# A change to a kernel

A Trainium2 kernel in raw Bass. Each change is traced through the code before it is run; then its result is given, and at the end why.

## The inputs

From the reference program:

~~~python
D_MODEL = 1024
BATCH = 1
SEQ = 512
DEPTH = 2
N_HEADS = 16
HEAD_DIM = 64
A_HEADS = 8
B_HEADS = 8
MOBA_BLOCK = 256
MOBA_TOPK = 3
MOBA_Q_CHUNK = 64
IDX_HEADS = 16
IDX_DIM = 64
DSA_TOPK_MAX = 256
DSA_Q_CHUNK = 128
DILATED_PATTERNS = ((128, 1), (512, 4), (2048, 16))
REL_BUCKETS = 32
REL_MAX_DIST = 128
D_FF = 2816
CONV_WIDTH = 3
RMS_EPS = 1e-6
DEPTH_2 = 1
CTX_LEN = 256
GRID_W = 64
BRANCH_WIDTH = 512
N_BRANCH = 3
A_KV_HEADS = 2
WINDOW = 128
B_KV_HEADS = 2
C_HEADS = 4
C_DK = 128
C_DV = 128
CHUNK = 64
BLOCK = 128
CONV_W = 3
ROPE_THETA = 10000.0
AXIS_ROPE_DIM = HEAD_DIM // 2
N_MOD = 6
EPS = 1e-6
NEG_BIG = -1e30
PROJ_SIZES = (A_HEADS * HEAD_DIM, A_KV_HEADS * HEAD_DIM, A_KV_HEADS * HEAD_DIM,
              B_HEADS * HEAD_DIM, B_KV_HEADS * HEAD_DIM, B_KV_HEADS * HEAD_DIM,
              C_HEADS * C_DK, C_HEADS * C_DK, C_HEADS * C_DK, C_HEADS * C_DV, C_HEADS * C_DV,
              N_BRANCH * D_MODEL)
PROJ_WIDTH = sum(PROJ_SIZES)
def setup_inputs(seed=0):
    out = dict(first_inputs(seed))
    for name, value in second_inputs(seed + 1).items():
        if name != "x":
            out[name + "_2"] = value
    return out
def setup_inputs(seed=0):
    import zlib
    import numpy as np
    out = dict(_drawn_inputs(seed))
    spreads = {}
    factors = {'idx_k_norm': 4.696,
     'attn_norm': 2.96,
     'final_norm': 2.809,
     'ctx_2': 4.4,
     'b_mod_2': 2.826,
     'norm_mix_2': 7.284,
     'norm_ffn_2': 9.971,
     'sink_a_2': 8.0,
     'qn_b_2': 8.0,
     'kn_b_2': 8.0,
     'gn_c_2': 8.0,
     'b_dw_2': 23.633}
    for name, (base, spread) in spreads.items():
        noise = np.random.default_rng([zlib.crc32(name.encode()), seed]).standard_normal(out[name].shape)
        drawn = base * np.exp(spread * noise) if base else spread * noise
        out[name] = jnp.asarray(drawn.astype(out[name].dtype))
    for name, factor in factors.items():
        out[name] = (out[name] * factor).astype(out[name].dtype)
    return out
~~~

## The kernel

This version passes the check below. Parts that the changes do not touch are left out, as marked.

~~~python
import math
from contextlib import ExitStack
import numpy as np
import concourse.bass as bass
from concourse import mybir
F = mybir.dt.float32
R = mybir.dt.float32r
U8 = mybir.dt.uint8
ALU = mybir.AluOpType
ACT = mybir.ActivationFunctionType
AX = mybir.AxisListType
S = 512
D = 1024
KD = 8
# ... lines 15 to 23 left out
N_SLOT = HALF * 128
# ... lines 25 to 83 left out
    def up(self, step, by=1):
        self.n += by
        self.value[step] = self.n
        return self.sem, by
    def at(self, step):
        return self.sem, 0 if self.counting else self.value[step]
# ... lines 90 to 97 left out
        self.do, self.seen = do, {}
    def wait_ge(self, sem, value):
        if self.seen.get(id(sem), 0) < value:
            self.do.wait_ge(sem, value)
            self.seen[id(sem)] = value
# ... lines 103 to 106 left out
def build_in(nc, t, out, ctx):
    signals = []
    def signal(name):
        signals.append(Signal(ctx.enter_context(nc.semaphore(name))))
        return signals[-1]
    def several(name, n):
        return [signal(f"{name}{i}") for i in range(n)]
# ... lines 114 to 136 left out
    XT = sb("XT", [128, KD, S])
    hH = sb("hH", [128, KD, S], R)
    hL = sb("hL", [128, KD, S], R)
    NR, NH = 3, 3
    ring_at = top[0]
    rawb = [sb(f"raw{i}", [128, N_SLOT]) for i in range(NR)]
# ... lines 143 to 190 left out
    ctxT = sb("ctxT", [128, KD, CTX], at=ctx_at)
# ... lines 192 to 201 left out
    hcH = sb("hcH", [128, KD, CTX], R, at=hc_at)
    hcL = sb("hcL", [128, KD, CTX], R, at=hc_at + 8192)
# ... lines 204 to 216 left out
    SP = sb("SP", [128, 2, 2, 769])
# ... lines 218 to 232 left out
    kdT = [sb(f"kdT{d}", [128, 5, 128]) for d in range(2)]
    kd1 = sb("kd1", [128, 640])
    f6 = sb("f6", [128, 2, 4])
    assert top[0] <= hc_at
    top[0] = hc_at + 16384
    t6_0 = sb("t6_0", [128, 768])
    PS = sb("PS", [128, 1536 + 128], at=top[0])
    top[0] += 6144
    t6 = [t6_0, sb("t6_1", [128, 768])]
    kcc = sb("kcc", [128, 1536 + 128], at=top[0])
    top[0] += 6144
    kd = [sb("kd0", [128, 640]), kd1]
    qts.append(sb("qt1", [128, S]))
    hf_pair = sb("hf_pair", [128, 2, S], at=hf_at)
    X = [hf_pair] + [sb(f"X{i}", [128, 2, S]) for i in (1, 2)]
    scT = in_blocks(ssum[:, :])
    sq_pair = sb("sq_pair", [128, 2, S], at=sq_at)
    st8 = [sb(f"st{i}", [128, 3, 128], at=tails[i]) for i in range(3)]
    lmask = sb("lmask", [128, 8, 128], U8, at=tails[5])
    vr = [sb(f"vr{i}", [128, 3, 128], at=tails[6 + i]) for i in range(2)]
    yHs = [sb(f"yH{i}", [128, 4, S], R, at=x) for i, x in enumerate((hc_at, mark3, mark4))]
    yL = sb("yL", [128, 12, S], R, at=mark1)
    acc1 = sb("acc1", [128, S], at=mark3 + 8192)
    assert mark3 + 8192 + 2048 <= mark4
    hcG = sb("hcG", [128, 4, S], at=hc_at + 8192)
    top[0] = hc_at + 16384
    mH = sb("mH", [128, KD, S], R)
    mLs = [sb(f"mL{k}", [128, S], R) for k in range(7)] + [sb("mL7", [128, S], R, at=hc_at + 8192)]
    gt, tmp = sq, hf
    accs = [ssum[:], acc1[:], XT[:, 0, :], XT[:, 1, :], ssum[:], acc1[:], hcG[:, 1, :], hcG[:, 2, :]]
    def yH(c):
        return yHs[c // 4][:, c % 4, :]
    def gate_at(n):
        return XT[:, n, :] if n < 7 else XT[:, 7, :] if n == 11 else hcG[:, n - 7, :]
    def state(d, c):
        n_ = 4 * d + c
        return st8[n_ // 3][:, n_ % 3, :]
    def mask(m):
        return lmask[:, m:m + 1, :].to_broadcast([128, 4, 128])
    def pair_of(x, m, a, step):
        b_ = LEVELS[m]
        both = x[:, a:a + 2 * step].rearrange("p (u m) -> p u m", u=2)[:, :, 0:S]
        return both.rearrange("p u (n r) -> p u n r", r=2 * b_)[:, :, :, 0:b_]
    def lower_upper(x, m):
        return pair_of(x, m, 0, 768 + LEVELS[m])
    def upper_lower(x, m):
        return pair_of(x, m, LEVELS[m], 768 - LEVELS[m])
    def middle(m):
        b_ = LEVELS[m]
        both = PS[:, b_ - 1:b_ - 1 + 2 * 769].rearrange("p (u m) -> p u m", u=2)[:, :, 0:S:2 * b_]
        return both.unsqueeze(3).to_broadcast([128, 2, S // (2 * b_), b_])
    def halves(x, m):
        return x.rearrange("p (n u j) -> p u n j", u=2, j=LEVELS[m])
    def x_at(h, m):
        return X[(8 * h + m) % 3]
    def prefix(d, a, b):
        return PS[:, 768 * d + a:768 * d + b]
    def key(d, a, b):
        return kcc[:, 768 * d + a:768 * d + b]
    def C(name, a=0, b=None):
        lo, hi = CN[name]
        return cn[:, lo + a:(hi if b is None else lo + b)]
    def M(name, a=0, b=None):
# ... lines 296 to 308 stand in the diff
    rs_ln, rs_s, hf_s, hh_s, hs_s, hl_v, hl_p = (
        signal(x) for x in ("rs_ln", "rs_s", "hf_s", "hh_s", "hs_s", "hl_v", "hl_p"))
    tab, tab_v = signal("tab"), signal("tab_v")
    ik_sq, ik_mm, ik_ln, ik_rs, ik_k, ik_h, ik_l, ik_t, ik_w = (
        signal(x) for x in ("ik_sq", "ik_mm", "ik_ln", "ik_rs", "ik_k", "ik_h", "ik_l", "ik_t", "ik_w"))
    sc_mm, sc_rl, sc_acc, tk_s = signal("sc_mm"), signal("sc_rl"), signal("sc_acc"), signal("tk_s")
    vt_mm, vt_c = signal("vt_mm"), signal("vt_c")
    at_b = signal("at_b")
    at_s, at_bz, at_i, at_m, at_x, at_r, at_p, at_t, at_c, at_pv, at_fh, at_low = (
        signal("at_" + x) for x in ("s", "bz", "i", "m", "x", "r", "p", "t", "c", "pv", "fh", "low"))
    ah_p = signal("ah_p")
    up_s, rt_mm, rt_c = signal("up_s"), signal("rt_mm"), signal("rt_c")
    cv_a, cv_v, sg_a, sg_p, gh_s, gl_s = (signal(x) for x in ("cv_a", "cv_v", "sg_a", "sg_p", "gh_s", "gl_s"))
    sg2, sgv = signal("sg2"), signal("sgv")
    d_c, mo_c, mo_v = several("d_c", 2), signal("mo_c"), signal("mo_v")
    gain_e = signal("gain_e")
    bl, rr_mm, rr_a = signal("bl"), signal("rr_mm"), signal("rr_a")
    rp_u, rp_c, rp_d, d_rot = signal("rp_u"), signal("rp_c"), signal("rp_d"), several("d_rot", 2)
    hn_s, hn_mm, hn_ln, hn_rs, hn_x = (signal(x) for x in ("hn_s", "hn_mm", "hn_ln", "hn_rs", "hn_x"))
    t6_mm, t6_c = signal("t6_mm"), signal("t6_c")
    g_fa, g_fv, g_sc, g_fe, g_ke, g_kd, g_kt, g_kc, g_kv, g_st = (
        signal("g_" + x) for x in ("fa", "fv", "sc", "fe", "ke", "kd", "kt", "kc", "kv", "st"))
    g_dq, g_dk, g_x, g_w1, g_w2, g_pm, g_cp, g_zi, g_qe, g_qa, g_o = (
        signal("g_" + x) for x in ("dq", "dk", "x", "w1", "w2", "pm", "cp", "zi", "qe", "qa", "o"))
    half_a = signal("half_a")
    g_oc, g_ty, g_tz = signal("g_oc"), signal("g_ty"), signal("g_tz")
    y_h, y_lv, y_lp, m_g, m_v, m_p, m_h, m_l, g_silu, fin_s, fin_g = (
        signal(x) for x in ("y_h", "y_lv", "y_lp", "m_g", "m_v", "m_p", "m_h", "m_l", "g_silu", "fin_s", "fin_g"))
    units = weight_units()
    at = {u: n for n, u in enumerate(units)}
    def size(n):
        return KTS[units[n][0]], 128
    apart = {at["up2", 22]: 0, at["up2", 1]: 1, at["up2", 23]: 2}
    def unit_before(n):
        n -= NH
        while n in apart:
            n -= NH
        return n
    def flat_of(buf, n):
        kt, nc_ = size(n)
        if n in apart and buf is wHb:
            return wHx[apart[n]][:]
        if n in apart and buf is wLb:
            return wLx[apart[n]][:]
        return buf[n % 3][:, :kt * nc_]
    def tiles_of(buf, n):
        return flat_of(buf, n).rearrange("p (k c) -> p k c", k=size(n)[0])
    def low_at(n):
        return w_lo.at(n)
    def sp_raw(sp, n):
        if n < len(units):
            if n >= NR:
                sp.wait_ge(*low_at(n - NR))
            sp.do.dma_start(flat_of(rawb, n), t[units[n][0]][units[n][1]]).then_inc(*d_raw[n % NR].up(n, 16))
    def ac_high(ac, n):
        if n < len(units):
            ac.wait_ge(*d_raw[n % NR].at(n))
            if n in apart:
                ac.wait_ge(*gemm.at(at["wout", 0]))
            elif n >= NH:
                ac.wait_ge(*gemm.at(unit_before(n)))
            ac.do.activation(flat_of(wHb, n), flat_of(rawb, n), ACT.Copy).then_inc(*w_hi.up(n))
    def ve_low(ve, n):
        if n < len(units):
            ve.wait_ge(*w_hi.at(n))
            ve.do.tensor_tensor(flat_of(wLb, n), flat_of(rawb, n), flat_of(wHb, n).bitcast(F),
                                ALU.subtract).then_inc(*w_lo.up(n))
    def pe_steps(pe, n, parts, group):
# ... lines 377 to 379 left out
        for k in range(kt):
            if n < 2 and k in (0, 4):
                pe.wait_ge(*(low_at(n) if k else half_lo.at(n)))
# ... lines 383 to 420 left out
    def pe_total(pe, z, n):
        pe.wait_ge(*(ss_v if z == "attn0" else ss_p).at((z, KD - 1)))
        pe.do.matmul(bank[7][:, :n], C("ones"), ssum[:, :n], start=True, stop=True).then_inc(*tot.up(z))
    def ac_scale(ac, z, n, to=rs):
# ... lines 425 to 434 left out
    def ac_half_square(ac, z, k, t):
        ac.wait_ge(*ss_p.at((z, k - 2)))
        ac.do.activation(sq[k % 2][:, tokens(t)], xt(k)[:, tokens(t)], ACT.Square).then_inc(*sq_s.up((z, k, t)))
# ... lines 438 to 450 left out
        pe.wait_ge(*sq_s.at((z, 7, 1)))
        pe.do.matmul(bank[7][:, tokens(1)], C("ones"), sq[1][:, tokens(1)], start=False, stop=True).then_inc(*tot.up((z, 1)))
    def ac_half_scale(ac, z, t):
        ac.wait_ge(*tot.at((z, t)))
        ac.wait_ge(*eps_s.at(0))
        ac.do.activation(rs[:, tokens(t)], bank[7][:, tokens(t)], ACT.Ln, scale=1.0 / D,
                         bias=eps_t[:, 0:1]).then_inc(*rs_ln.up((z, t)))
        ac.wait_ge(*rs_ln.at((z, t)))
        ac.do.activation(rs[:, tokens(t)], rs[:, tokens(t)], ACT.Exp, scale=-0.5).then_inc(*rs_s.up((z, t)))
    def pe_last_tiles(pe, z, key, ns, high, low, ready):
        for t in range(2):
            for m in (6, 7):
                n = ns[m - 6]
                if t == 0:
                    pe.wait_ge(*low_at(n))
                    pe.wait_ge(*x_s.at((key, m - 3)))
                elif m == 6:
                    pe.wait_ge(*x_s.at((key, 5)))
                else:
                    pe.wait_ge(*x_s.at((key, 6, 0)))
                part = (lambda k, t=t: high(k)[:, tokens(t)], lambda k, t=t: low(k)[:, tokens(t)],
                        bank[tile_banks[m, t]][:, tokens(t)], ready)
                last = size(n)[0] - 1
                for k in range(last + 1):
                    pe_tile(pe, n, part, k, t == 1 and k == last, half_a.up((key, m)) if t == 0 and k == last else None)
                    if (t, m, k) == (1, 6, 5):
                        pe_half_total(pe, z, 7, 0)
                    elif (t, m, k) == (1, 7, 9):
                        pe_half_total(pe, z, 6, 1)
    def ve_half_tile(ve, key, n, m, t, scale):
        ve.wait_ge(*(gemm.at(n) if t else half_a.at((key, m))))
        ve.wait_ge(*x_before(key, m))
        x_ = xt(m)[:, tokens(t)]
        ve.do.scalar_tensor_tensor(x_, bank[tile_banks[m, t]][:, tokens(t)], scale, x_, ALU.mult,
                                   ALU.add).then_inc(*x_s.up((key, m) if t else (key, m, 0)))
    def ve_half_norm(ve, k, t):
        if k >= 2:
            ve.wait_ge(*hl_v.at(("ffn2", k - 2, t)))
        ve.do.scalar_tensor_tensor(hf[k % 2][:, tokens(t)], xt(k)[:, tokens(t)], gf[:, k:k + 1], rs[:, tokens(t)], ALU.mult,
                                   ALU.mult).then_inc(*hf_s.up(("ffn2", k, t)))
    def ac_half_high(ac, k, t):
        ac.wait_ge(*hf_s.at(("ffn2", k, t)))
        ac.do.activation(hH[:, k, tokens(t)], hf[k % 2][:, tokens(t)], ACT.Identity,
                         bias=shift_f(k)).then_inc(*hh_s.up(("ffn2", k, t)))
    def ve_half_low(ve, k, t):
        ve.wait_ge(*hh_s.at(("ffn2", k, t)))
        ve.do.scalar_tensor_tensor(hL[:, k, tokens(t)], hf[k % 2][:, tokens(t)], shift_f(k),
                                   hH[:, k, tokens(t)].bitcast(F), ALU.add, ALU.subtract).then_inc(*hl_v.up(("ffn2", k, t)))
    def ac_gain(ac, z, k):
        ac.do.activation(hH[:, k, :], xt(k), ACT.Identity, scale=M(z, k, k + 1)).then_inc(*hh_s.up((z, k)))
    def ve_gain(ve, z, k):
        ve.wait_ge(*hh_s.at((z, k)))
        ve.do.scalar_tensor_tensor(hL[:, k, :], xt(k), M(z, k, k + 1), hH[:, k, :].bitcast(F), ALU.mult,
                                   ALU.subtract).then_inc(*hl_v.up((z, k)))
    def pe_factor(pe, layer):
        pe.wait_ge(*rs_s.at(f"attn{layer}"))
        for i in range(4):
            ins = pe.do.transpose(bank[7][:, i * 16:i * 16 + 16], rs[0:16, i * 128:i * 128 + 128],
                                  C("ident", 0, 16)[0:16, :])
        ins.then_inc(*rt_mm.up(layer))
    def ve_factor(ve, layer):
        ve.wait_ge(*rt_mm.at(layer))
        if layer:
            ffn0_done(ve)
# ... lines 515 to 537 stand in the diff
        sp.do.dma_start(oh[:], t["onehot"]).then_inc(*d_oh.up(0, 16))
        sp.do.dma_start(mrow[:], t["maskrow"]).then_inc(*d_mrow.up(0, 16))
        for n in range(3, 6):
            sp_raw(sp, n)
    def sp_table(sp):
        sp.wait_ge(*tab_v.at(0))
        sp.wait_ge(*tab_v.at(1))
        sp.do.dma_start(t["toep"], mrow[:]).then_inc(*d_toep.up(0, 16))
    def pe_first_norm(pe):
        pe.wait_ge(*d_cn.at(0))
        pe_total(pe, "attn0", S)
        pe.wait_ge(*d_rel.at(0))
        pe.wait_ge(*d_oh.at(0))
        pe.do.matmul(bank[4][0:32, :], rel[:], oh[:, 0:512], start=True, stop=True)
        pe.do.matmul(bank[5][0:32, 0:TOEP - 512], rel[:], oh[:, 512:TOEP], start=True, stop=True).then_inc(*tab.up(0))
    def ac_begin(ac):
        ac.wait_ge(*d_half.at(0))
# ... lines 555 to 567 stand in the diff
        for k in range(KD):
            ac_square(ac, "attn0", k, xt(k))
        ac.wait_ge(*d_sm.at(0))
    def ve_begin(ve):
        ve.do.memset(eps_t[:], EPS).then_inc(*eps_s.up(0))
        ve.do.memset(sc1[:, 56:57], EPS * EPS).then_inc(*eps_s.up(1))
# ... lines 574 to 580 stand in the diff
        ve_half_weight(ve, 1, half_hi, half_lo, 0)
        ve_half_weight(ve, 1, w_hi, w_lo, 512)
        ve_low(ve, 2)
        for k in range(1, KD):
            add_square(ve, ss_v, "attn0", k, S)
        ve.wait_ge(*d_sm.at(0))
    def ac_half_weight(ac, n, high, a):
        ac.do.activation(flat_of(wHb, n)[:, a:a + 512], flat_of(rawb, n)[:, a:a + 512], ACT.Copy).then_inc(*high.up(n))
    def ve_half_weight(ve, n, high, low, a):
        ve.wait_ge(*high.at(n))
        ve.do.tensor_tensor(flat_of(wLb, n)[:, a:a + 512], flat_of(rawb, n)[:, a:a + 512],
                            flat_of(wHb, n)[:, a:a + 512].bitcast(F), ALU.subtract).then_inc(*low.up(n))
    def ve_table(ve):
        ve.wait_ge(*tab.at(0))
        ve.wait_ge(*d_mrow.at(0))
        ve.do.tensor_tensor(mrow[:, 0:512], bank[4][0:32, :], mrow[:, 0:512], ALU.add).then_inc(*tab_v.up(0))
        ve.do.tensor_tensor(mrow[:, 512:TOEP], bank[5][0:32, 0:TOEP - 512], mrow[:, 512:TOEP],
                            ALU.add).then_inc(*tab_v.up(1))
    class Unit:
        def __init__(self, layer, u, name, index, kind, c, half=0):
            self.layer, self.u, self.n, self.kind, self.c, self.half = layer, u, at[name, index], kind, c, half
            self.name, self.index = name, index
            self.bank = bank[u] if name == "we" and u < 2 else bank[2 + u % 2]
            self.ticks = KTS[name]
    def layer_units(layer):
        names = [("we", 0, "ki", 0)] + [("we", 1 + c, "qi", c) for c in range(8)] if layer == 0 else []
        for p in range(8):
            for i, kind in enumerate("qkv"):
                names.append(("we", 9 + (p // 4) * 12 + 4 * i + p % 4, kind, p) if layer == 0 else
                             ("wq1", 8 * i + p, kind, p))
        names += [(f"wo{layer}", 8 * half + m, "wo", m, half) for half in range(2) for m in range(8)]
        return [Unit(layer, u, *x) for u, x in enumerate(names)]
    fill = [layer_units(layer) for layer in range(2)]
    def qkv(layer, kind, p):
        return next(x for x in fill[layer] if x.kind == kind and x.c == p)
    def evicted(x):
        if x.kind == "ki":
            return ev_v.at((x.n, "w"))
        if x.kind in ("q", "k", "qi"):
            return ev_v.at(x.n)
        if x.kind == "v":
            return vt_c.at((x.layer, x.c))
        if x.kind == "wo":
            return x_s.at(((x.name, x.half), x.c))
        return ev_a.at(x.n)
    def layer_order(a):
        if a.layer == 1:
            out_ = [("ticks", 24)]
            per = [(3, 3)] * 28 + [(2, 2)] * 6 + [(0, 0)]
            last = 8 + 32
        else:
            out_ = [("ticks", 58)]
            for n in range(24):
                out_ += [("ticks", 1), ("index", n), ("ticks", 1)]
            out_.append(("ticks", 2))
            per = [(4, 3)] * 6 + [(3, 3)] * 18 + [(2, 2)] * 6 + [(2, 1)] * 4 + [(0, 0)]
            last = 2 + 32
        for s, (n, m) in enumerate(per):
            keep = [("keep", 2 if s < 2 else 3)] if a.layer == 0 and s < 18 else []
            out_ += [("half", s), ("ticks", n), ("half", s)] + keep + [("ticks", m)]
        return out_ + [("ticks", last)]
    def follow(a, ticks, steps, index=None, keep=None):
        for what, n in layer_order(a):
# ... lines 644 to 648 left out
            elif what == "index" and index is not None:
                index(n)
# ... lines 651 to 691 left out
    def ac_fill(ac, layer):
# ... lines 693 to 701 left out
        for x in fill[layer]:
# ... lines 703 to 725 left out
            if x.kind == "wo" and x.half == 1:
# ... lines 727 to 732 left out
                ac_square(ac, z, x.c, xt(x.c))
# ... lines 734 to 776 left out
    def sp_fill(sp, layer):
        for x in fill[layer]:
            for i in range(x.ticks):
                if i == x.ticks // 2 and x.u:
                    sp_raw(sp, fill[layer][x.u - 1].n + 6)
                if i < x.ticks - 1:
                    yield
            if x.u == len(fill[layer]) - 1:
                sp_raw(sp, x.n + 6)
# ... lines 786 to 867 left out
    def ve_index(ve, n):
# ... lines 869 to 880 left out
        if c == 7:
            ve.wait_ge(*sc_acc.at((n, 1)))
            ve.wait_ge(*d_cn.at(0))
# ... lines 884 to 901 left out
    def wide_parts(s, u):
# ... lines 903 to 905 left out
        else:
            blocks = [b for b in (i - 1, i) if b >= 0] + [4, 5] + [b for b in (i + 1,) if b < 4]
            runs = [len(blocks[:blocks.index(4)]), 2] + [1] * (i < 3)
# ... lines 909 to 923 left out
    def pe_wide_turn(pe, s, n):
        k = wide_turns.index((s, n))
# ... lines 926 to 986 left out
    def ac_wide_turn(ac, s, n):
        k = wide_turns.index((s, n))
# ... lines 989 to 1189 left out
                ve.wait_ge(*at_r.at((a.key, s)))
                for u in range(2):
                    if u in shared(a, s):
                        continue
                    h = 2 * p + u
                    p_ = Pr[:, s % 2, u, :128 * (i + 1)]
                    ve.do.tensor_scalar(p_, p_, den[:, h:h + 1, i], None, ALU.mult).then_inc(*at_p.up((a.key, s, u)))
            yield
    def rows_of(a):
        return 16 if a.key == "C1" else 0
    def is_masked(a, s):
        return a.key == "E0" and s >= 16 and a.block_of(s) > 0
    def sp_toeplitz(sp, a, p):
        for h in (2 * p, 2 * p + 1):
            if p >= 2:
                s = 4 * (p - 2) + 3
                sp.wait_ge(*at_m.at((a.key, s, h % 2)))
                if is_masked(a, s):
                    sp.wait_ge(*at_bz.at((a.key, s, h % 2)))
            elif a.key == "E0":
                sp.wait_ge(*d_toep.at(0))
            else:
                ffn0_done(sp)
            src = bass.AP(t["toep"].tensor, (rows_of(a) + h) * TOEP, [[1, 128], [1, 512]])
            sp.do.dma_start(tm[h % 4][:], src).then_inc(*d_tm[h % 4].up((a.key, h), 16))
    def sp_tiles(sp, a):
        for s in range(35):
            if s == 0 and a.layer:
                sp_toeplitz(sp, a, 0)
                sp_toeplitz(sp, a, 1)
            elif s % 4 == 1 and 5 <= s < 28:
                sp_toeplitz(sp, a, s // 4 + 1)
            yield
            yield
    def ve_toeplitz(ve, a):
        def bias(h, i, s, u):
            if is_masked(a, s):
                ve.wait_ge(*at_bz.at((a.key, s, u)))
                return sq[u][:, :128 * (i + 1)]
            ve.wait_ge(*d_tm[h % 4].at((a.key, h)))
            return tm[h % 4][:, 384 - 128 * i:512]
        return bias
    def po_masked(po, a):
        steps = [s for s in range(32) if is_masked(a, s)]
        for k, s in enumerate(steps):
            i = a.block_of(s)
            W = 128 * (i + 1)
            for u in range(2):
                h = 2 * (s // 4) + u
                po.wait_ge(*d_tm[h % 4].at((a.key, h)))
                po.wait_ge(*tk_s.at(i))
                if k:
                    po.wait_ge(*at_m.at((a.key, steps[k - 1], u)))
                else:
                    po.wait_ge(*(ik_mm.at(0), tot.at("attn0"))[u])
                po.do.tensor_tensor(sq[u][:, :W], tm[h % 4][:, 384 - 128 * i:512], sco[i][:],
                                    ALU.add).then_inc(*at_bz.up((a.key, s, u)))
    def ac_last_total(ac, z):
        ac.wait_ge(*tot.at({"ffn0": "attn0", "attn1": "ffn0", "ffn1": "attn1", "ctx": "ffn1", "end1": "ctx",
                            "final": ("ffn2", 1)}[z]))
        if z == "ffn0":
            ac.wait_ge(*at_m.at(("E0", 31, 1)))
            ac.wait_ge(*ik_k.at(0))
# ... lines 1253 to 1263 stand in the diff
        ve.wait_ge(*x_before(key, m))
        ve.do.tensor_tensor(xt(m), b, xt(m), ALU.add).then_inc(*x_s.up((key, m)))
    def po_squares(po, z, m, n=S):
        last = {"ffn2": 5, "final": 5, "end1": 6}.get(z, KD - 1)
        if 1 <= m <= last:
            add_square(po, ss_p, z, m, n)
    def sp_units(sp, name, lo, hi):
        for i in range(lo, hi):
            sp_raw(sp, at[name, i] + 6)
    def mod_rows(u):
        return 2 if u < 16 else 1
    def mod_last(u):
        return mo_v.at((u, mod_rows(u) - 1))
    def mod_units(layer, half, j):
        return [24 * layer + 12 * half + j - 3] if j >= 3 else []
    def mod_down(layer, half, m):
        return [] if m % 2 else [24 * layer + 12 * half + 8 + m // 2]
    def ve_mods(ve, layer, these):
        for u in these:
            W_ = mbuf[u % 4]
            ve.wait_ge(*d_mod[u % 4].at(u))
            for r_ in range(mod_rows(u)):
                ve.wait_ge(*mo_c.at((layer, r_)))
                last = r_ == mod_rows(u) - 1
                if not last and u:
                    ve.wait_ge(*mo_v.at((u - 1, 0)))
                ve.do.tensor_tensor_reduce(W_[:] if last else mjunk[:], W_[:], cbc[r_][:], 1.0, M("bmod", u, u + 1),
                                           ALU.mult, ALU.add, modT[:, u, r_:r_ + 1]).then_inc(*mo_v.up((u, r_)))
    def sp_mod(sp, u, start):
        if u % 24 >= 4:
            sp.wait_ge(*mod_last(u - 4))
        elif start is not None:
            start(sp)
        sp.do.dma_start(mbuf[u % 4][:], t["wmod"][u]).then_inc(*d_mod[u % 4].up(u, 16))
    def sp_mods(sp, layer, these):
        for u in these:
            if u + 4 < 24 * layer + 24:
                sp_mod(sp, u + 4, None)
    def sp_mod_c(sp, layer, r_):
        src = bass.AP(t["cvec"].tensor, r_ * D, [[0, 128], [1, D]])
        sp.do.dma_start(cbc[r_][:], src).then_inc(*d_c[r_].up(layer, 16))
    TAPS1 = ((0, 2), (1, 1), (2, 0))
    TAPS2 = ((0, 1), (1, 0), (-1, 2))
    small = {0: ("cw0", "cb0"), 1: ("cw1", "cb1"), 2: ("dw2", "db2")}
    normed = {0: "ffn0", 1: "ffn1", 2: "ffn2"}
    onward = {0: "attn1", 1: "end1", 2: "final"}
    last_mix = (at["wo0", 15], at["wo1", 15], at["wout", 7])
    def ffn_free(lane, layer):
        if layer == 0:
            lane.wait_ge(*gemm.at(at["wo0", 15]))
            lane.wait_ge(*at_pv.at(("E0", 7)))
            lane.wait_ge(*at_low.at(("E0", 7)))
            lane.wait_ge(*at_bz.at(("E0", 30, 1)))
        elif layer == 1:
            lane.wait_ge(*gemm.at(at["wo1", 15]))
            lane.wait_ge(*at_pv.at(("C1", 7)))
            lane.wait_ge(*at_low.at(("C1", 7)))
        else:
            lane.wait_ge(*gemm.at(at["wout", 7]))
            lane.wait_ge(*m_l.at(7))
            lane.wait_ge(*x_s.at(("wout", 7)))
    def pe_ffn(pe, layer):
        up, down, z = f"up{layer}", f"dn{layer}", normed[layer]
# ... lines 1327 to 1330 left out
        for half in range(2):
# ... lines 1332 to 1352 left out
            for m in range(8):
# ... lines 1354 to 1362 left out
                if m == 0:
                    first = steps
# ... lines 1365 to 1371 left out
                if m:
                    for x in (first, steps) if m == 1 else (steps,):
# ... lines 1374 to 1394 left out
    def pe_first_units(pe):
# ... lines 1396 to 1404 left out
        for k in range(KD):
# ... lines 1406 to 1409 left out
        for slot in range(KD + 2 * len(ns) - 2):
            for i, (n, b) in enumerate(ns):
                if 0 <= slot - 2 * i < KD:
                    k = slot - 2 * i
                    pe_tile(pe, n, part(b, 1), k, k == KD - 1)
    def ac_ffn(ac, layer):
        up, down, z = f"up{layer}", f"dn{layer}", normed[layer]
# ... lines 1417 to 1420 left out
        else:
# ... lines 1422 to 1424 left out
            for k in range(KD):
# ... lines 1426 to 1430 left out
            for k in range(KD):
                ac_half_high(ac, k, 1)
        j0 = (TAPS2 if layer == 2 else TAPS1)[0][1]
        for half in range(2):
# ... lines 1435 to 1466 left out
            elif layer == 1:
# ... lines 1468 to 1470 left out
                for k in range(KD):
                    ac_square(ac, "ctx", k, ctxT[:, k, :])
            for m in range(8):
# ... lines 1474 to 1481 left out
                if half == 1:
                    ac.wait_ge(*x_s.at(((down, 1), m)))
                    if layer == 1:
                        gain = M("final", m, m + 1)
                        if m == 0:
                            ac.wait_ge(*cv_v.at((1, 21, "g")))
                            ac.do.activation(ssum_g[:], xt(m), ACT.Square, scale=gain).then_inc(*sg2.up(m))
                        elif m < 7:
# ... lines 1490 to 1493 left out
                            ac.do.activation(hf[0][:], xt(m), ACT.Square, scale=gain).then_inc(*sg2.up(m))
# ... lines 1495 to 1499 left out
                    ac_square(ac, onward[layer], m, xt(m))
# ... lines 1501 to 1508 left out
    def ve_ffn(ve, layer, scale=None):
        up, down, z = f"up{layer}", f"dn{layer}", normed[layer]
# ... lines 1511 to 1519 left out
        else:
            ve.wait_ge(*m_p.at((7, 2)))
            for t in range(2):
                ve.wait_ge(*rs_s.at((z, t)))
                for k in range(KD):
# ... lines 1525 to 1529 left out
                ve_half_low(ve, KD - 1, t)
        for half in range(2):
# ... lines 1532 to 1554 left out
            for m in range(8):
# ... lines 1556 to 1563 left out
                else:
                    ve.wait_ge(*gemm.at(n))
                    ve.wait_ge(*x_before((down, half), m))
                    ve.do.scalar_tensor_tensor(xt(m), bank[4 + m % 3], scale(m), xt(m), ALU.mult,
# ... lines 1568 to 1583 left out
                elif half == 1 and layer == 1 and m == 7:
                    ve.wait_ge(*x_s.at(((down, 1), 7)))
                    ve.wait_ge(*gain_e.at(1))
                    ve.do.scalar_tensor_tensor(hf[0][:], xt(7), sc1[:, 57:58], xt(7), ALU.mult, ALU.mult).then_inc(*sgv.up("last"))
# ... lines 1588 to 1607 left out
    def po_ffn(po, layer):
        if layer == 2:
            po.wait_ge(*hl_v.at(("ffn2", KD - 1, 1)))
# ... lines 1611 to 1628 left out
    def sp_ffn(sp, layer):
        up, down = f"up{layer}", f"dn{layer}"
# ... lines 1631 to 1637 left out
        for half in range(2):
            for j in range(HALF):
                n = half * HALF + j
                sp_raw(sp, at[up, n] + 6)
                sp_raw(sp, at[up, 22 + n] + 6)
                if layer < 2:
                    sp_mods(sp, layer, mod_units(layer, half, j))
            for m in range(8):
                sp_raw(sp, at[down, half * 8 + m] + 6)
# ... lines 1647 to 1675 left out
    def rope_before(key, n):
        i = ropes2.index(key)
        return ropes2[i - n] if i >= n else None
    def rope_temp(key):
        return hf[ropes2.index(key) % 2]
# ... lines 1681 to 1688 left out
    def sp_rope(sp, key):
        src, to = rope_source(sp, key), rope_temp(key)
# ... lines 1691 to 1695 left out
        z = ropes2.index(key) % 2
        sp.do.dma_start(to[0:128:2, :], src[1:128:2, :]).then_inc(*d_rot[z].up((key, 0), 16))
        sp.do.dma_start(to[1:128:2, :], src[0:128:2, :]).then_inc(*d_rot[z].up((key, 1), 16))
    def rotated(lane, key):
        lane.wait_ge(*d_rot[ropes2.index(key) % 2].at((key, 1)))
    def ve_rope(ve, key):
        rotated(ve, key)
        ve.wait_ge(*d_rope[1].at(0))
        ve.do.tensor_tensor(rope_temp(key)[:], rope_temp(key)[:], ropes[1][:], ALU.mult).then_inc(*rp_u.up(key))
    def po_rope(po, key):
        src, dst = rope_source(po, key), rope_to(key)
        po.wait_ge(*d_rope[0].at(0))
# ... lines 1708 to 1729 left out
        ac.do.activation(factor, b, ACT.Ln, scale=1.0 / 64, bias=eps_t[:, 0:1]).then_inc(*hn_ln.up(key))
# ... lines 1731 to 1733 left out
        ac.do.activation(factor, factor, ACT.Exp, scale=-0.5).then_inc(*hn_rs.up(key))
# ... lines 1735 to 1758 left out
    def pe_block2(pe):
        ns = [unit2(*x) for x in front2]
        pe.wait_ge(*up_s.at((1, 21, "g")))
        for i, n in enumerate(ns):
# ... lines 1763 to 1765 left out
            for k in range(KD):
# ... lines 1767 to 1769 left out
        for slot in range(KD + 4):
            for i, n in enumerate(ns):
                if 0 <= slot - 2 * i < KD:
                    k = slot - 2 * i
                    pe_tile(pe, n, h_part(pe, "mix2", bank[2 * i]), k, k == KD - 1)
# ... lines 1775 to 1804 left out
        to = vtmp[g][:, 0:S] if kind == "v" else ktmp[g]
# ... lines 1806 to 1814 left out
        ac.do.activation(qtmp[c], bank[b], ACT.Copy, scale=(-0.125, 1.0)[g]).then_inc(*ev_a.up(n))
    def ac_block2(ac):
# ... lines 1817 to 1823 left out
        for k in range(KD):
# ... lines 1825 to 1845 left out
    def ve_block2(ve):
# ... lines 1847 to 1861 left out
        for k in range(KD):
# ... lines 1863 to 1865 left out
            ve.do.scalar_tensor_tensor(hf[k % 2][:], xt(k), sc1[:, 48 + k:49 + k], rr[:], ALU.mult,
# ... lines 1867 to 1869 left out
        part_low(KD - 1)
# ... lines 1871 to 1888 left out
    def ve_stream(ve, a, b):
        ve.wait_ge(*rs_s.at("end1"))
        for k in range(a, b):
            ve.do.scalar_tensor_tensor(xt(k), xt(k), M("final", k, k + 1), rs[:], ALU.mult,
# ... lines 1893 to 1897 left out
    def sp_block2(sp):
        ffn1_done(sp)
        sp.wait_ge(*hl_v.at(("ctx", 7)))
        sp.do.dma_start(ropes[0][:], t["ropes"][:, 0, :]).then_inc(*d_rope[0].up(0, 16))
        sp.do.dma_start(ropes[1][:], t["ropes"][:, 1, :]).then_inc(*d_rope[1].up(0, 16))
        sp.do.dma_start(band[:], t["band"]).then_inc(*d_band.up(0, 16))
        for i, y in enumerate(front2 + units2):
            sp_raw(sp, unit2(*y) + 6)
# ... lines 1906 to 1914 left out
        for c in range(4):
            sp_raw(sp, unit2("q", 1, c) + 6)
# ... lines 1917 to 1919 left out
        sp.do.dma_start(t["park"], XT[:]).then_inc(*d_park.up(0, 16))
# ... lines 1921 to 2019 left out
    def bank_reader(n, b):
        every = [x for h in range(5) for x in fill_units(h)]
        for p, what in reversed(every[:[x[0] for x in every].index(n)]):
# ... lines 2023 to 2027 left out
    def g_unit_before(n):
        every = [x for h in range(5) for x in fill_units(h)]
        i = [x[0] for x in every].index(n)
        return every[i - 1] if i else None
    def g_read(n, what):
        return ev_a.at(n if what in "qsg" else (n, "ctx"))
# ... lines 2034 to 2059 left out
    def ac_heads(ac, h):
        if h == 0:
            yield from ac_queries(ac)
        for n, what in fill_units(h):
# ... lines 2064 to 2070 left out
            if what == "g":
                if gate_of[n] < 7:
                    ac.wait_ge(*d_park.at(0))
# ... lines 2074 to 2085 left out
            else:
                if h and what == "v":
                    ac.wait_ge(*t6_mm.at(("h", h - 1)))
                elif h:
                    ac.wait_ge(*g_fv.at((h - 1, "fb".index(what), 1)))
# ... lines 2091 to 2126 left out
    def ve_output(ve, h):
        ve.wait_ge(*g_o.at(h))
        ve.wait_ge(*d_park.at(0))
        ve.wait_ge(*hn_s.at(("t", h)))
        ve.do.tensor_scalar(XT[:, 7, :], bank[2], M("gn"), None, ALU.mult).then_inc(*g_oc.up(h))
# ... lines 2132 to 2138 left out
    def ve_tail(ve, h):
        ve.wait_ge(*hn_rs.at(("t", h)))
        if h < 3:
            ve.do.tensor_tensor(rs[:], XT[:, 7, :], rs[:], ALU.mult).then_inc(*g_ty.up(h))
# ... lines 2143 to 2428 left out
    def sp_recurrence(sp):
        g_begin(sp)
        sp.do.dma_start(lmask[:], t["lmask"]).then_inc(*d_lm.up(0, 16))
        for n, _ in fill_units(0)[-3:]:
            sp_raw(sp, n + 6)
        for h in range(1, 5):
            for n, _ in fill_units(h):
                sp_raw(sp, n + 6)
    def pe_merge(pe):
# ... lines 2438 to 2454 left out
        for one in steps:
            for _ in range(KD - 1):
# ... lines 2457 to 2470 left out
    def ac_merge(ac):
# ... lines 2472 to 2493 left out
        for m in range(6):
# ... lines 2495 to 2498 left out
            ac_square(ac, "ffn2", m, xt(m))
# ... lines 2500 to 2504 left out
    def ve_merge(ve):
        ve.wait_ge(*g_o.at(3))
        for n, (m, br) in enumerate(MERGE):
            z = n % 2
            if n >= N_EARLY:
                ve_low(ve, at[gate_unit(n)] + 3)
            if n >= N_EARLY:
                ve_low(ve, at["wbr", 8 * br + m] + 3)
            ve.wait_ge(*gemm.at(at["wbr", 8 * br + m]))
            ve.wait_ge(*m_g.at((m, br)))
            if br == 0:
                if m in (4, 5):
                    ve.wait_ge(*m_h.at(m - 4))
                    ve.wait_ge(*m_l.at(m - 4))
                to = accs[m]
            else:
                users = [x for i, x in enumerate(MERGE) if i < n and i % 2 == z and x[1]]
                if users:
                    ve.wait_ge(*m_p.at(users[-1]))
                to = tmp[z][:]
            gate = gate_at(n) if n < N_EARLY else gt[z][:]
            ve.do.tensor_tensor(to, bank[6 + z], gate, ALU.mult).then_inc(*m_v.up((m, br)))
            if n < N_EARLY:
                ve_low(ve, at["wbr", 8 * br + m] + 3)
            if n < 3:
                for c in ((8,), (9, 10), (11,))[n]:
                    ve_split(ve, c)
        for m in range(6):
            n = at["wout", m]
            ve.wait_ge(*gemm.at(n))
            ve.wait_ge(*x_before("wout", m))
            ve.do.scalar_tensor_tensor(xt(m), bank[4 + m % 3], modT[:, 16 + m, 0:1], xt(m), ALU.mult,
                                       ALU.add).then_inc(*x_s.up(("wout", m)))
            ve_low(ve, n + 3)
        ve_wout_half(ve, 6, 0)
        ve_low(ve, at["wout", 6] + 3)
        ve_wout_half(ve, 7, 0)
        ve_low(ve, at["wout", 7] + 3)
        ve_low(ve, at["up2", 23])
        ve_wout_half(ve, 6, 1)
    def ve_wout_half(ve, m, t):
        ve_half_tile(ve, "wout", at["wout", m], m, t, modT[:, 16 + m, 0:1])
    def po_merge(po):
        for n, (m, br) in enumerate(MERGE):
            if br:
                po.wait_ge(*m_v.at((m, br)))
                if br == 2:
                    po.wait_ge(*m_p.at((m, 1)))
                po.do.tensor_tensor(accs[m], accs[m], tmp[n % 2][:], ALU.add).then_inc(*m_p.up((m, br)))
            if br == 2:
                po.wait_ge(*m_h.at(m))
                po.wait_ge(*m_p.at((m, 2)))
                if m == 7:
                    po.wait_ge(*m_v.at(MERGE[7]))
                po.do.tensor_tensor(mLs[m][:], accs[m], mH[:, m, :].bitcast(F), ALU.subtract).then_inc(*m_l.up(m))
        for m in range(6):
            po_squares(po, "ffn2", m)
        for t in range(2):
            for m in (6, 7):
                po_half_square(po, "ffn2", m, t)
    def sp_merge(sp):
        for n, (m, br) in enumerate(MERGE):
            if n >= N_EARLY:
                sp_raw(sp, at[gate_unit(n)] + 6)
            sp_raw(sp, at["wbr", 8 * br + m] + 6)
            if n in (10, 12, 14):
# ... lines 2571 to 2580 stand in the diff
    def tensor_program(pe):
        pe.wait_ge(*warm_s.at(0))
        for n_ in (512, 512, 256):
            ins = pe.do.matmul(bank[7][:, 0:n_], ssum[:, 0:128], ssum[:, 0:n_], start=True, stop=True)
        ins.then_inc(*warm_p.up(0))
        follow(E0, pe_fill(pe, 0), pe_pairs(pe, E0), lambda n: pe_index(pe, n))
        pe_ffn(pe, 0)
        follow(C1, pe_fill(pe, 1), pe_pairs(pe, C1))
        pe_ffn(pe, 1)
        pe_block2(pe)
        gens = {}
        beside(pe_wide(pe), lambda: ticks(gens, pe_heads, pe, 0, 1))
        pe_recurrence(pe, gens)
        pe_merge(pe)
        pe_ffn(pe, 2)
    def scalar_program(ac):
        ac.do.preload_act_table_set("natural_log_exp_and_others")
        ac_begin(ac)
        follow(E0, ac_fill(ac, 0), ac_pairs(ac, E0), lambda n: ac_index(ac, n))
        ac_ffn(ac, 0)
        ac_second(ac)
        follow(C1, ac_fill(ac, 1), ac_pairs(ac, C1))
        ac_ffn(ac, 1)
        ac_block2(ac)
        gens = {}
        beside(ac_wide(ac), lambda: ticks(gens, ac_heads, ac, 0, 1), 1)
        ac_recurrence(ac, gens)
        ac_merge(ac)
        ac_ffn(ac, 2)
        ac_half_scale(ac, "final", 0)
        for m in (6, 7):
            ac.wait_ge(*x_s.at((("dn2", 1), m)))
            ac_half_square(ac, "final", m, 1)
            for k in range(7) if m == 6 else (7,):
                ac.wait_ge(*sq_s.at(("final", k, 1) if k >= 6 else ("final", k)))
                x_ = xt(k)[:, tokens(1)]
                ac.do.activation(x_, x_, ACT.Copy, scale=M("final2", k, k + 1)).then_inc(*fin_g.up(k))
        ac_half_scale(ac, "final", 1)
    def vector_program(ve):
        ve_begin(ve)
        follow(E0, ve_fill(ve, 0), ve_pairs(ve, E0, ve_toeplitz(ve, E0)), lambda n: ve_index(ve, n), ve_keep(ve))
        ve_ffn(ve, 0)
        follow(C1, ve_fill(ve, 1), ve_pairs(ve, C1, ve_toeplitz(ve, C1)))
        ve_ffn(ve, 1)
        ve_block2(ve)
        ve.do.memset(nothing[:], 0.0).then_inc(*bl.up("nothing"))
        ve.wait_ge(*bl.at("nothing"))
        gens = {}
        beside(ve_wide(ve), lambda: ticks(gens, ve_heads, ve, 0, 1))
        ve_recurrence(ve, gens)
        ve_merge(ve)
        ve_ffn(ve, 2, lambda m: modT[:, 40 + m, 0:1])
        for t in range(2):
            ve.wait_ge(*rs_s.at(("final", t)))
            for k in range(KD if t == 0 else 0):
                x_ = xt(k)[:, tokens(t)]
                ve.do.scalar_tensor_tensor(x_, x_, M("final2", k, k + 1), rs[:, tokens(t)], ALU.mult,
                                           ALU.mult).then_inc(*fin_s.up((k, t)))
                if t == 0 and k == 1:
                    ve_half_tile(ve, ("dn2", 1), at["dn2", 14], 6, 1, modT[:, 46, 0:1])
            if t == 0:
                ve_half_tile(ve, ("dn2", 1), at["dn2", 15], 7, 1, modT[:, 47, 0:1])
            for a, b in last_stores if t else ():
                ve.wait_ge(*fin_g.at(b - 1))
                x_ = XT[:, a:b, tokens(t)]
                ve.do.tensor_tensor(x_, x_, rs[:, tokens(t)].unsqueeze(1).to_broadcast([128, b - a, 256]),
                                    ALU.mult).then_inc(*fin_s.up((b - 1, t)))
    def pool_program(po):
        po.do.memset(ssum[:], 0.0).then_inc(*warm_s.up(0))
# ... lines 2650 to 2661 left out
    def sync_program(sp):
# ... lines 2663 to 2668 left out
        for n, _ in fill_units(0)[:-3]:
            sp_raw(sp, n + 6)
# ... lines 2671 to 2673 left out
        for k in range(0, KD, 2):
            sp.wait_ge(*fin_s.at((k + 1, 0)))
            sp.do.dma_start(out[:, k:k + 2, tokens(0)], XT[:, k:k + 2, tokens(0)]).then_inc(*d_out.up((k, 0), 16))
        for a, b in last_stores:
            sp.wait_ge(*fin_s.at((b - 1, 1)))
            sp.do.dma_start(out[:, a:b, tokens(1)], XT[:, a:b, tokens(1)]).then_inc(*d_out.up((b - 1, 1), 16))
        sp.wait_ge(*d_out.at((KD - 1, 1)))
# ... lines 2681 to 2751 left out
def lay(i):
# ... lines 2753 to 2775 left out
    o["xT"] = np.ascontiguousarray(g["x"][0].T.reshape(8, 128, S).transpose(1, 0, 2))
# ... lines 2777 to 2798 left out
def kernel(**inputs):
# ... lines 2800 to 2805 left out
    t["park"] = nc.dram_tensor("park", (128, KD, S), F, kind="Internal").ap()
    t["toep"] = nc.dram_tensor("toep", (32, TOEP), F, kind="Internal").ap()
    out = nc.dram_tensor("out_y", (128, KD, S), F, kind="ExternalOutput").ap()
# ... lines 2809 to 2812 left out
~~~

## The check

Each version is built for the chip and then run in the instruction-level simulator with its race detector on. The run must end, and the outputs must be finite and agree with the reference within bounds. A version can fail by a data race, a semaphore race, a deadlock, NaN or inf, wrong values, a read of memory that it has not written, or a refusal by the build. The simulator fills memory that was never written with NaN and refuses most reads of bytes that still belong to an earlier tile. The race detector takes semaphore waits and drains, with what follows from them, as order. Queue order serves between TensorE's matmuls and transposes, except in the row-tile case below; on another engine it does not order a compute instruction's write after an earlier compute instruction's read, whatever the distance. It also counts as data races, when nothing orders them, two engines on one PSUM bank and 32-partition quadrant, reads included; two matmuls from different row tiles of one tiling mode into one bank and quadrant; and two Pool instructions in which different Q7 cores both read or both write the same 16 partitions, the cores being counted from each operand's start partition. A wait on an engine's compute instruction covers its earlier compute instructions. Most reads of SBUF or PSUM bytes last written under another tensor's name are refused, padding included.

## Change 1, to the kernel above

~~~diff
--- before.py
+++ after.py
@@ -296,13 +296,13 @@
         lo, hi = SM[name]
         return sm[:, lo + a:(hi if b is None else lo + b)]
     ident = C("ident")
-    d_x, d_cn, d_sm, d_sm0 = several("d_x", 6), signal("d_cn"), signal("d_sm"), signal("d_sm0")
+    d_x, d_cn, d_sm, d_sm0 = several("d_x", KD), signal("d_cn"), signal("d_sm"), signal("d_sm0")
     d_half, half_hi, half_lo, warm_s, warm_p = (signal(x) for x in ("d_half", "half_hi", "half_lo", "warm_s", "warm_p"))
     d_raw = several("d_raw", NR)
     d_rel, d_oh, d_mrow, d_toep = signal("d_rel"), signal("d_oh"), signal("d_mrow"), signal("d_toep")
     d_tm, d_mod = several("d_tm", 4), several("d_mod", 4)
     d_ctx, d_band, d_lm, d_out = (signal(f"d_{x}") for x in ("ctx", "band", "lm", "out"))
-    d_rope, d_park, d_back = several("d_rope", 2), signal("d_park"), several("d_back", 4)
+    d_rope, d_park = several("d_rope", 2), signal("d_park")
     w_hi, w_lo, gemm = signal("w_hi"), signal("w_lo"), signal("gemm")
     ev_a, ev_v = signal("ev_a"), signal("ev_v")
     eps_s, x_s, sq_s, ss_v, ss_p, tot = (signal(x) for x in ("eps_s", "x_s", "sq_s", "ss_v", "ss_p", "tot"))
@@ -515,23 +515,21 @@
         ve.do.tensor_copy(rsT[:].rearrange("p a b -> p (a b)"), bank[7][:, 0:64]).then_inc(*rt_c.up(layer))
     def xt(k):
         return XT[:, k, :]
-    X_PIECES = ((0, 1), (1, 2), (2, 3), (3, 4), (4, 6), (6, 8))
-    def x_here(k):
-        return d_x[[a <= k < b for a, b in X_PIECES].index(True)].at(0)
     def sp_begin(sp):
-        def x_tiles(i):
-            a, b = X_PIECES[i]
-            sp.do.dma_start(XT[:, a:b, :], t["xT"][:, a:b, :]).then_inc(*d_x[i].up(0, 16))
-        first = t[units[0][0]][units[0][1]]
-        sp.do.dma_start(flat_of(rawb, 0)[:, 0:512], first[:, 0:512]).then_inc(*d_half.up(0, 16))
-        x_tiles(0)
+        def x_tile(k):
+            sp.do.dma_start(xt(k), t["xT"][:, k, :]).then_inc(*d_x[k].up(0, 16))
+        def half_raw(n, a, s):
+            sp.do.dma_start(flat_of(rawb, n)[:, a:a + 512], t[units[n][0]][units[n][1]][:, a:a + 512]).then_inc(*s.up(n, 16))
+        half_raw(0, 0, d_half)
+        x_tile(0)
         sp.do.dma_start(sm[:, 0:8], t["smalls"][:, 0:8]).then_inc(*d_sm0.up(0, 16))
-        x_tiles(1)
-        sp.do.dma_start(flat_of(rawb, 0)[:, 512:1024], first[:, 512:1024]).then_inc(*d_raw[0].up(0, 16))
-        for i in range(2, 6):
-            x_tiles(i)
-        for n in range(1, 3):
-            sp_raw(sp, n)
+        x_tile(1)
+        half_raw(0, 512, d_raw[0])
+        for k in range(2, KD):
+            x_tile(k)
+        half_raw(1, 0, d_half)
+        half_raw(1, 512, d_raw[1])
+        sp_raw(sp, 2)
         sp.do.dma_start(sm[:, 8:], t["smalls"][:, 8:]).then_inc(*d_sm.up(0, 16))
         sp.do.dma_start(cn[:], t["consts"]).then_inc(*d_cn.up(0, 16))
         sp.do.dma_start(rel[:], t["rel"]).then_inc(*d_rel.up(0, 16))
@@ -555,13 +553,14 @@
         ac_half_weight(ac, 0, half_hi, 0)
         ac.wait_ge(*d_sm0.at(0))
         for k in range(KD):
-            ac.wait_ge(*x_here(k))
+            ac.wait_ge(*d_x[k].at(0))
             ac_gain(ac, "attn0", k)
             if k == 1:
                 ac.wait_ge(*d_raw[0].at(0))
                 ac_half_weight(ac, 0, w_hi, 512)
+        ac.wait_ge(*d_half.at(1))
+        ac_half_weight(ac, 1, half_hi, 0)
         ac.wait_ge(*d_raw[1].at(1))
-        ac_half_weight(ac, 1, half_hi, 0)
         ac_half_weight(ac, 1, w_hi, 512)
         ac_high(ac, 2)
         ac.wait_ge(*warm_p.at(0))
@@ -574,7 +573,7 @@
         ve_half_weight(ve, 0, half_hi, half_lo, 0)
         ve.wait_ge(*d_sm0.at(0))
         for k in range(KD):
-            ve.wait_ge(*x_here(k))
+            ve.wait_ge(*d_x[k].at(0))
             ve_gain(ve, "attn0", k)
             if k == 1:
                 ve_half_weight(ve, 0, w_hi, w_lo, 512)
@@ -1253,11 +1252,11 @@
     def x_before(key, m):
         mix = {"dn0": ("wo0", 1), "dn1": ("wo1", 1), "dn2": "wout"}
         if key == "wout":
-            return d_back[m // 2].at(0)
+            return d_x[m // 2].at("back")
         if key[1]:
             return x_s.at(((key[0], 0), m))
         if key[0] == "wo0":
-            return x_here(m)
+            return d_x[m].at(0)
         return x_s.at(((("dn0", 1) if key[0] == "wo1" else mix[key[0]]), m))
     def ve_add(ve, key, m, b, n):
         ve.wait_ge(*gemm.at(n))
@@ -2571,10 +2570,10 @@
                 i = (n - 8) // 2
                 sp.wait_ge(*m_v.at(MERGE[2 * i]))
                 sp.wait_ge(*m_v.at(MERGE[2 * i + 1 if i < 3 else 11]))
-                sp.do.dma_start(XT[:, 2 * i:2 * i + 2, :], t["park"][:, 2 * i:2 * i + 2, :]).then_inc(*d_back[i].up(0, 16))
+                sp.do.dma_start(XT[:, 2 * i:2 * i + 2, :], t["park"][:, 2 * i:2 * i + 2, :]).then_inc(*d_x[i].up("back", 16))
             elif n == 18:
                 sp.wait_ge(*m_l.at(3))
-                sp.do.dma_start(XT[:, 0:2, :], t["park"][:, 0:2, :]).then_inc(*d_back[0].up(0, 16))
+                sp.do.dma_start(XT[:, 0:2, :], t["park"][:, 0:2, :]).then_inc(*d_x[0].up("back", 16))
         sp_units(sp, "wout", 0, 8)
     def shift_f(k):
         return modT[:, 24 + k, 0:1]
~~~

### Trace

1. The hunks in order.
 - Signals: `d_x` goes from 6 to `KD` = 8 semaphores; `d_back` (4) is dropped.
 - `sp_begin`: `X_PIECES` and `x_here` go. There is one DMA per `XT[:, k, :]`, and weight unit 1 is loaded as two 512-column halves on `d_half` and `d_raw[1]`.
 - `ac_begin`: waits on `d_x[k].at(0)`. A new `d_half.at(1)` wait precedes the first half of unit 1, and `d_raw[1].at(1)` precedes the second.
 - `ve_begin`: waits on `d_x[k].at(0)`.
 - `x_before`: "wout" reads `d_x[m // 2].at("back")`, "wo0" reads `d_x[m].at(0)`.
 - `sp_merge`: the reloads from `park` count on `d_x[i]` under "back".

2. Semaphore budget. Before, 6 + 4 = 10 semaphores served `d_x` and `d_back`; after, 8 do. The total falls by two, so no shortage can come from this. No buffer changes size.

3. Coverage of `XT`. `x_tile(0)` and `x_tile(1)` are followed by `for k in range(2, KD)`, so k = 0, 1, 2, ..., 7 each get one DMA of [128, 512] and one increment of 16 on their own semaphore. Source `t["xT"][:, k, :]` has the same shape. Readers `ac_gain` and `ve_gain` wait for `d_x[k]` ≥ 16 for that same k. Trips 0, 4 and 7 match tile to semaphore. Closed.

4. Does the reuse of `d_x[i]` for "back" make two increments meet one wait? The value map is step 0 → 16 and "back" → 32. For n = 10, 12, 14, `i` = 1, 2, 3; n = 18 gives 0. Both Scalar and Vector wait for 16 on every `d_x[k]` in their opening loops. The reload on SP follows `m_v` waits (or `m_l.at(3)`), Vector and Pool results from the merge. `ve_merge` itself follows Vector's opening program, and it waits on `m_g`, which by its name comes from Scalar; that increment stands in left-out lines. The first 16 are thus consumed before "back" can be issued. "wout" m = 0..5 uses index 0, 0, 1, 1, 2, 2; m = 6, 7 uses 3. Each is the pair that `XT[:, 2*i:2*i+2, :]` reloads. For "wo0" the wait of 16 on Vector repeats one already in `seen`, so nothing new is emitted. Closed.

5. Unit 1's data. `flat_of(rawb, 1)` is `rawb[1][:, :1024]` if its K count is 8, as unit 0's slices 0:512 and 512:1024 also assume. Columns 0:512 come from `half_raw(1, 0, d_half)`, columns 512:1024 from `half_raw(1, 512, d_raw[1])`. Scalar reads the first after `d_half.at(1)` and the second after `d_raw[1].at(1)`. Vector reads each behind `half_hi.at(1)` or `w_hi.at(1)`, which Scalar's copies raise. Every byte has a writer before the read, if the waits hold what they name.

6. Values on `d_raw[1]`. Only the second half of unit 1 raises it, to 16. Next on it is unit 4, whose `sp_raw` waits `low_at(1)` first, since 4 ≥ `NR` = 3. That low part follows Scalar's wait of 16. A single DMA is outstanding at a time. `d_raw[0]` likewise has one DMA until unit 3 waits `low_at(0)`. Closed.

7. Values on `d_half`. In `sp_begin`, `half_raw(0, 0, d_half)` does `s.up(0, 16)`: value 16. Later `half_raw(1, 0, d_half)` does `s.up(1, 16)`: value 32. `ac_begin` opens with `ac.wait_ge(*d_half.at(0))`, that is ≥ 16, then `ac_half_weight(ac, 0, half_hi, 0)`. Question: can the 16 come from the second DMA, wholly or partly?

8. The SP instructions between the two are `x_tile(0)`, the `smalls` DMA, `x_tile(1)`, `half_raw(0, 512, ...)`, then six more `x_tile` calls. None is a wait; the helpers contain only `dma_start(...).then_inc(...)`. SP therefore issues unit 1's first half without knowing that unit 0's has landed, and without knowing that Scalar has passed its wait of 16.

9. Does order on one queue help? The Trainium skill's page "DMA: Bandwidth & Descriptors" says that completion is not FIFO per issuing engine. It says too that when two in-flight DMAs share one semaphore, a wait for the earlier multiple can pass on the later one's engine completions. With 16 engines each adding 1, fifteen from unit 0 plus one from unit 1 already make 16. So the wait for 16 in `ac_begin` has two possible sets of increments, and nothing printed orders the second behind that wait. The old code raised `d_half` once, so the wait was unambiguous there. The wait of 32 is sound, needing both totals.

10. Are other shared DMA semaphores proof that this is tolerated? `d_rot[z]` takes two DMAs, but `rotated` waits only for the last, (key, 1). `d_out` is raised many times, and its printed wait names the final one, `(KD - 1, 1)`. Those waits need the whole sum. `d_half` differs: an intermediate value is waited for while a later increment is free to arrive.

11. Remaining: Scalar's order is `half_hi` 0, `w_hi` 0, `half_hi` 1, `w_hi` 1, then `ac_high(ac, 2)`, and Vector consumes in the same order, so no cycle arises. Whether left-out lines still name `x_here` or `d_back` cannot be seen.

12. Weighing. The fault at `d_half` is present at the start of every schedule: 16 is awaited while two unordered DMAs may both feed it. As a consequence Scalar's read of `rawb[0][:, 0:512]` is loosely ordered too, but the ambiguous wait comes first and is a semaphore matter. Steps 3 to 6 closed otherwise. The forecast is a report of a semaphore race on `d_half`.

Verdict before the run: it fails with a semaphore race (chance of passing: 8 in 100).

### Result

The version failed with a semaphore race.

~~~text
SemaphoreRace: SP (I-201) increments semaphore 111:d_half from 16 to 32 and is not ordered after Activation (I-17596)'s wait for it >= 16, which can be met by SP (I-190) (incremented it to 16) and also by this update: on hardware the wait may pass after either.
~~~

## Trying a fix

Steps 7 to 9 found it: I-190 is `half_raw(0, 0, d_half)`, I-201, eleven DMAs later, `half_raw(1, 0, d_half)`, and I-17596 is Scalar's `d_half.at(0)`. Unit 1's half needs its own semaphore; that keeps the split and the early issue, which an SP wait would delay.

~~~diff
--- before.py
+++ after.py
@@ -299,4 +299,5 @@
     d_x, d_cn, d_sm, d_sm0 = several("d_x", KD), signal("d_cn"), signal("d_sm"), signal("d_sm0")
     d_half, half_hi, half_lo, warm_s, warm_p = (signal(x) for x in ("d_half", "half_hi", "half_lo", "warm_s", "warm_p"))
+    d_half1 = signal("d_half1")
     d_raw = several("d_raw", NR)
     d_rel, d_oh, d_mrow, d_toep = signal("d_rel"), signal("d_oh"), signal("d_mrow"), signal("d_toep")
@@ -528,5 +529,5 @@
         for k in range(2, KD):
             x_tile(k)
-        half_raw(1, 0, d_half)
+        half_raw(1, 0, d_half1)
         half_raw(1, 512, d_raw[1])
         sp_raw(sp, 2)
@@ -559,5 +560,5 @@
                 ac.wait_ge(*d_raw[0].at(0))
                 ac_half_weight(ac, 0, w_hi, 512)
-        ac.wait_ge(*d_half.at(1))
+        ac.wait_ge(*d_half1.at(1))
         ac_half_weight(ac, 1, half_hi, 0)
         ac.wait_ge(*d_raw[1].at(1))
~~~

`d_half` and `d_half1` now each carry one increment of 16, so each wait has one possible source. The addition leaves nine semaphores where `d_x` and `d_back` had ten, so the budget holds. Unit 4 overwrites `rawb[1]` only after `low_at(1)`, behind both halves' reads. The remaining risk is a hidden fault in the "back" reuse of `d_x`, or a left-out line that names a removed signal; step 4's ordering makes the first unlikely. Chance of passing: 90 in 100.

The patched version passed the check.

The run confirms that separate semaphores remove the race and that the reuse of `d_x` for "back" passes; it was not run on a chip. The patch cures the fault: `d_half` and `d_half1` each count one DMA, with no added wait. It gives up one semaphore and keeps the split and the early issue. The forecast's open point, a left-out line that names a removed signal, did not show.

## Why change 1 failed

For a wait for at least a count, an increment that it did not count is safe when it is ordered after the wait, or after the increments that the wait counted. Here neither order holds: the race message reports the first as missing, and SP issues I-201 with no wait for the full count of I-190. The Trainium skill's DMA page gives the mechanism that step 9 cites. Before the change `d_half` was raised once.

A run on a chip could go wrong: that page reports stale reads on trn2 from such sharing in one test program. Here Scalar's copy could read stale bytes of `rawb[0][:, 0:512]`. How often the timing would occur is not known.

The trace in hindsight. The forecast of the trace was right. Steps 7 to 9 decided it, and they hold, as do the count of SP instructions in step 8 and the ten semaphores against eight in step 2. Step 10's "need the whole sum" is too broad for `d_rot[z]`: it is indexed by `ropes2.index(key) % 2`, so with more than two keys an earlier key's wait names an intermediate total, and the order that would make it safe is not in the printed lines. Step 4 rested partly on left-out lines, for the `m_g` increment, and step 11 left unseen uses of `x_here` and `d_back` open; the patched version keeps the removal of both names and the "back" reuse, and the check accepts them.

To carry over. When a change puts another DMA on a semaphore already in use, check whether any wait names an intermediate total, and whether the issue of the later DMA is ordered after that wait, or after the earlier DMA's full count has arrived. The order may run through waits on other engines; either one is enough.
